# A change to a kernel

A Trainium2 kernel in Tile. Each change is traced through the code before it is run; then its result is given, and at the end why.

## The inputs

From the reference program:

~~~python
D_MODEL = 1024
BATCH = 1
SEQ = 512
DEPTH = 1
HEAD_DIM = 64
RWKV_HEADS = 8
RWKV_WIDTH = RWKV_HEADS * HEAD_DIM
ATT_Q_HEADS = 8
ATT_KV_HEADS = 2
ATT_GROUP = ATT_Q_HEADS // ATT_KV_HEADS
ATT_WIDTH = ATT_Q_HEADS * HEAD_DIM
KV_WIDTH = ATT_KV_HEADS * HEAD_DIM
WINDOW = 128
BLOCK = 128
DECAY_LORA = 32
ICLR_LORA = 32
GATE_LORA = 96
D_FF = 2816
N_BRANCH = 2
RMS_EPS = 1e-6
GN_EPS = 64e-5
RWKV_COLS = 3 * RWKV_WIDTH + DECAY_LORA + ICLR_LORA + GATE_LORA
ATT_COLS = ATT_WIDTH + 2 * KV_WIDTH
GATE_COLS = N_BRANCH * D_MODEL
IN_COLS = RWKV_COLS + ATT_COLS + GATE_COLS
kernel_name = "rwkv7_swa_sink_macaron_hybrid"
_first_inputs = setup_inputs
_narrow_inputs = setup_inputs
~~~

## The kernel

This version passes the check below.

~~~python
from contextlib import ExitStack, contextmanager
from itertools import zip_longest
import concourse.bass as bass
import concourse.tile as tile
from concourse import mybir
from concourse._compat import with_exitstack
from concourse.masks import make_identity
F32 = mybir.dt.float32
F32R = mybir.dt.float32r
U8 = mybir.dt.uint8
AF = mybir.ActivationFunctionType
ALU = mybir.AluOpType
AX = mybir.AxisListType
P = 128
T = 512
RW = 512
D = 1024
KT = D // P
DFF = 2816
FT = DFF // P
HALVES = ((0, 12), (12, 10))
HD = 64
C = 64
NCH = T // C
NB = T // P
DECAY = 0.6065306597126334
RMS_EPS = 1e-6
GN_EPS = 64e-5
NEG = -1.0e30
TINY = 1.0e-24
COL_R, COL_K, COL_V, COL_L = 0, 512, 1024, 1536
COL_Q, COL_AK, COL_AV, COL_GR, COL_GA = 1696, 2208, 2336, 2464, 3488
WU = 512
WB = {"a": (4, 4, 4), "b": (3, 3, 3)}
JOBS = ("k0 r0 v0 K V q0 k1 r1 v1 q1 g0 k2 r2 v2 g1 q2 g2 k3 r3 v3 g3 q3 "
        + " ".join([f"g{c}" for c in range(4, 16)] + [f"b{c}" for c in range(8)])).split()
STEPS = "p0 c p1 w0 a1 p2 w1 a2 p3 a3 w2 w3".split()
RATIO = 1.5
class InOrder:
    def __init__(self, tc, engine):
        self.tc, self.engine = tc, engine
    def __getattr__(self, name):
        f = getattr(self.engine, name)
        return lambda *a, **k: self.tc.keep_in_program_order(f(*a, **k))
class Interleaved:
    def __init__(self, pe, ahead):
        self.pe, self.ahead, self.credit = pe, ahead, 0.0
    def spend(self, ns):
        self.credit += RATIO * ns
        while self.credit > 0:
            d = next(self.ahead, 1e9)
            self.credit = self.credit - d if d < 1e9 else 0.0
    def matmul(self, out, lhsT, rhs, **k):
        self.pe.matmul(out, lhsT=lhsT, rhs=rhs, **k)
        self.spend(4 * max(_free(lhsT), _free(rhs)) / 2.4)
    def transpose(self, out, in_, ident):
        self.pe.transpose(out, in_, ident)
        self.spend(_free(in_) / 2.4)
def _free(a):
    n = 1
    for d in a.shape[1:]:
        n *= d
    return n
@with_exitstack
def hybrid_layer_kernel(
    ctx: ExitStack,
    tc: tile.TileContext,
    x, ffn1_norm, ffn1_w_gate, ffn1_w_up, ffn1_w_down, mix_norm, w_in,
    rwkv_mu, rwkv_w0, rwkv_w_lora_up, rwkv_a0, rwkv_a_lora_up, rwkv_g_lora_up,
    rwkv_k_k, rwkv_k_a, rwkv_r_k, rwkv_ln_w, rwkv_ln_b,
    attn_q_norm, attn_k_norm, attn_sinks,
    w_branch_rwkv, w_branch_attn, w_out,
    ffn2_norm, ffn2_w_gate, ffn2_w_up, ffn2_w_down, final_norm,
    out,
    dbg=None,
):
    nc = tc.nc
    v, s, g, pe, dma = nc.vector, nc.scalar, nc.gpsimd, nc.tensor, nc.sync
    ALLP = slice(0, P)
    const = ctx.enter_context(tc.tile_pool(name="const", bufs=1))
    big = ctx.enter_context(tc.tile_pool(name="big", bufs=1))
    wpool = ctx.enter_context(tc.tile_pool(name="wpool", bufs=4))
    gp = ctx.enter_context(tc.tile_pool(name="gp", bufs=1))
    dram = ctx.enter_context(tc.tile_pool(name="dram", bufs=1, space=bass.MemoryType.DRAM))
    cur = {}
    ps = ctx.enter_context(tc.tile_pool(name="ps", bufs=4, space=bass.MemoryType.PSUM))
    def debug(name, ap):
        if dbg is not None and name in dbg:
            dma.dma_start(out=dbg[name], in_=ap)
    BUFS = {"g": 10, "w": 10, "t": 4, "hl": 4, "sm": 2, "fs": 2, "pt": 2, "AR": 2, "UV": 2, "GT": 2, "X": 2, "Zq": 2, "GI": 2,
            "bv": 2, "qn": 2, "S": 3, "tb": 2, "gt": 1, "xt": 4, "P1": 1, "rq": 2, "rd": 2, "Z": 2, "YT": 2, "h": 24, "mg": 16, "o": 1}
    def slot(tag="g", shape=(P, T), dtype=F32, name=None):
        pool = gp if tag in ("g", "t", "hl", "sm", "fs", "gt") else cur["p"]
        return pool.tile(list(shape), dtype, tag=tag, name=name or tag, bufs=BUFS.get(tag, 1))
    @contextmanager
    def phase(name):
        with tc.tile_pool(name=name, bufs=1) as p_:
            cur["p"] = p_
            yield
    def psmm(st="a"):
        return ps.tile([P, T], F32, tag="mm" + st, name="mm", bufs=1)
    def pssm(st="a"):
        return ps.tile([P, T], F32, tag="sm" + st, name="sm", bufs=3)
    def load_raw(src, nk, nc_, st):
        raw = wpool.tile([P, WU], F32, tag="wr" + st, name="wr", bufs=WB[st][0])
        dma.dma_start(out=raw[:, :nk * nc_].rearrange("p (k c) -> p k c", c=nc_), in_=src)
        return raw
    def split_w(raw, nk, nc_, st):
        n = nk * nc_
        nb = WB[st]
        hi = wpool.tile([P, WU], F32R, tag="wh" + st, name="wh", bufs=nb[1])
        lo = wpool.tile([P, WU], F32R, tag="wl" + st, name="wl", bufs=nb[2])
        s.copy(out=hi[:, :n], in_=raw[:, :n])
        v.tensor_tensor(out=lo[:, :n], in0=raw[:, :n], in1=hi[:, :n].bitcast(F32), op=ALU.subtract)
        return (hi[:, :n].rearrange("p (k c) -> p k c", c=nc_),
                lo[:, :n].rearrange("p (k c) -> p k c", c=nc_))
    def load_cols(w, c0, ncols, k0=0, k1=KT, st="a", raws=None):
        r = []
        view = None if raws else w.rearrange("(k p) c -> p k c", p=P)
        step = WU // ncols
        for k in range(k0, k1, step):
            n = min(step, k1 - k)
            raw = raws.pop(0) if raws else load_raw(view[:, k:k + n, c0:c0 + ncols], n, ncols, st)
            hi, lo = split_w(raw, n, ncols, st)
            r += [(hi[:, i, :], lo[:, i, :]) for i in range(n)]
        return r
    def mm3(acc, lhs, rhs, first=True, last=True):
        n = len(lhs)
        for k in range(n):
            (ah, al), (bh, bl) = lhs[k], rhs[k]
            pe.matmul(acc, lhsT=ah, rhs=bh, start=(first and k == 0), stop=False)
            pe.matmul(acc, lhsT=ah, rhs=bl, start=False, stop=False)
            pe.matmul(acc, lhsT=al, rhs=bh, start=False, stop=(last and k == n - 1))
    def split(src, hi, lo):
        s.copy(out=hi, in_=src)
        v.tensor_tensor(out=lo, in0=src, in1=hi.bitcast(F32), op=ALU.subtract)
    ident = const.tile([P, P], F32, name="ident")
    make_identity(nc, ident)
    ones = const.tile([P, P], F32, name="ones")
    g.memset(ones, 1.0)
    bones = const.tile([P, P], F32, name="bones")
    g.memset(bones, 0.0)
    g.memset(bones[0:HD, 0:HD], 1.0)
    g.memset(bones[HD:P, HD:P], 1.0)
    eps_rms = const.tile([P, 1], F32, name="eps_rms")
    g.memset(eps_rms, RMS_EPS)
    ffn1 = phase("ffn1")
    ffn1.__enter__()
    xv = x[0].rearrange("(b p) d -> p b d", p=P)
    fn1 = slot("fn1", (P, P))
    dma.dma_start(out=fn1[0:KT, :], in_=ffn1_norm[0].rearrange("(n p) -> n p", p=P))
    xtok = []
    first = {}
    def load_x(j):
        t_ = slot("xt", (P, NB, 2 * P))
        dma.dma_start(out=t_, in_=xv[:, :, j * 2 * P:(j + 1) * 2 * P])
        xtok.append(t_)
    def load_first(which, w, u, st):
        view = w.rearrange("(k p) c -> p k c", p=P)
        first.setdefault(which, []).append(load_raw(view[:, 4 * u:4 * u + 4, 0:P], 4, P, st))
    load_x(0)
    load_first("g", ffn1_w_gate[0], 0, "a")
    load_x(1)
    load_first("u", ffn1_w_up[0], 0, "b")
    load_x(2)
    load_x(3)
    load_first("g", ffn1_w_gate[0], 1, "a")
    load_first("u", ffn1_w_up[0], 1, "b")
    vps = pssm()
    pe.transpose(vps[:, 0:KT], fn1[0:KT, :], ident[0:KT, 0:KT])
    fn1c = const.tile([P, KT], F32, name="fn1c")
    v.tensor_copy(out=fn1c, in_=vps[:, 0:KT])
    xT = [slot("g", name="xT") for k in range(KT)]
    x1d = dram.tile([D, T], F32, name="x1d")
    xh = [big.tile([P, T], F32R, name=f"xh{k}") for k in range(KT)]
    xl = [big.tile([P, T], F32R, name=f"xl{k}") for k in range(KT)]
    xhl = list(zip(xh, xl))
    rs = big.tile([P, T], F32, name="rs")
    def gain_split(k, src, gcol):
        a = s.activation(xh[k], src, AF.Copy, scale=gcol)
        return a, v.scalar_tensor_tensor(out=xl[k], in0=src, scalar=gcol, in1=xh[k].bitcast(F32),
                                         op0=ALU.mult, op1=ALU.subtract)
    ssq_acc = {}
    def ssq_add(k, src, e=None):
        sq = slot("t")
        s.activation(sq, src, AF.Square)
        if k == 0:
            ssq_acc["t"] = sq
        else:
            o = slot("t")
            e = e or (v if k in (1, 3, 5, 7) else g)
            e.tensor_tensor(out=o, in0=ssq_acc["t"], in1=sq, op=ALU.add)
            ssq_acc["t"] = o
    def newton(var, y0, o, tag="t", add=None):
        t_ = slot(tag)
        s.activation(t_, y0, AF.Square)
        if add is None:
            v.tensor_tensor(out=t_, in0=var, in1=t_, op=ALU.mult)
        else:
            v.scalar_tensor_tensor(out=t_, in0=var, scalar=add, in1=t_, op0=ALU.add, op1=ALU.mult)
        v.scalar_tensor_tensor(out=o, in0=t_, scalar=-3.0, in1=y0, op0=ALU.add, op1=ALU.mult)
    def rs_finish():
        p_ = pssm()
        pe.matmul(p_, lhsT=ones, rhs=ssq_acc["t"], start=True, stop=True)
        var = slot("t")
        s.activation(var, p_, AF.Identity, scale=1.0 / D, bias=eps_rms)
        y0 = slot("t")
        s.activation(y0, var, AF.Abs_reciprocal_sqrt)
        m_ = slot("t")
        newton(var, y0, m_)
        v.tensor_scalar(out=rs, in0=m_, scalar1=-0.5, scalar2=None, op0=ALU.mult)
    pe, v, s = (InOrder(tc, e) for e in (nc.tensor, nc.vector, nc.scalar))
    pgu = [pssm("a"), pssm("b")]
    wgu = [[], []]
    def first_split(j):
        wgu[j] += load_cols(None, 0, P, 0, 4, st="ab"[j], raws=first["gu"[j]])
    def first_mm(k):
        for j in (0, 1):
            mm3(pgu[j], wgu[j][k:k + 1], xhl[k:k + 1], first=(k == 0), last=(k + 1 == KT))
    for k in range(KT):
        p_ = psmm("ab"[k % 2])
        for b in range(NB):
            pe.transpose(p_[:, b * P:(b + 1) * P], xtok[k // 2][:, b, (k % 2) * P:(k % 2 + 1) * P], ident)
        if k % 2:
            s.copy(out=xT[k], in_=p_)
        else:
            v.tensor_copy(out=xT[k], in_=p_)
        started = gain_split(k, xT[k], fn1c[:, k:k + 1])
        if k in (0, 1, 3, 4):
            first_split(1 - k % 2 if k > 2 else k)
        if k > 1:
            first_mm(k - 2)
        if k == KT - 1:
            nextw = [load_cols(ffn1_w_gate[0], P, P), load_cols(ffn1_w_up[0], P, P, st="b")]
    for k in (KT - 2, KT - 1):
        first_mm(k)
    pe, v, s = nc.tensor, nc.vector, nc.scalar
    later = ExitStack()
    for i_ in started:
        later.enter_context(tc.issue_after(i_.ins))
    for k in range(KT):
        ssq_add(k, xT[k], v)
    rs_finish()
    cen = const.tile([P, HD], F32, name="cen")
    for h in (0, 1):
        v.tensor_scalar(out=cen[h * HD:(h + 1) * HD, :], in0=ident[h * HD:(h + 1) * HD, h * HD:(h + 1) * HD],
                        scalar1=-1.0 / HD, scalar2=None, op0=ALU.add)
    gmask = const.tile([P, 3, C], F32, name="gmask")
    g.memset(gmask, 1.0)
    for h in (0, 1):
        sl = gmask[h * HD:(h + 1) * HD]
        for a_, op_ in ((0, ALU.is_gt), (1, ALU.is_ge)):
            g.affine_select(out=sl[:, a_, :], in_=sl[:, a_, :], compare_op=op_, fill=0.0,
                            base=0, channel_multiplier=-1, pattern=[[1, C]])
    mcur = const.tile([P, P], F32, name="mcur")
    g.memset(mcur, 1.0)
    g.affine_select(out=mcur, in_=mcur, compare_op=ALU.is_ge, fill=0.0, base=0, channel_multiplier=-1,
                    pattern=[[1, P]])
    pprev = const.tile([P, P], U8, name="pprev")
    pf = slot("t")[:, 0:P]
    g.memset(pf, 1.0)
    g.affine_select(out=pf, in_=pf, compare_op=ALU.is_gt, fill=0.0, base=0, channel_multiplier=-1,
                    pattern=[[1, P]])
    v.tensor_copy(out=pprev, in_=pf)
    negs = const.tile([P, 1], F32, name="negs")
    g.memset(negs, NEG)
    smask = const.tile([P, NCH, C], F32, name="smask")
    g.memset(smask, 1.0)
    g.memset(smask[:, :, 0:1], 0.0)
    ctiny = const.tile([P, 1], F32, name="ctiny")
    g.memset(ctiny, -TINY)
    ctiny2 = const.tile([P, 1], F32, name="ctiny2")
    g.memset(ctiny2, TINY)
    eps_gn = const.tile([P, 1], F32, name="eps_gn")
    g.memset(eps_gn, GN_EPS)
    rows = {}
    vin = slot("vin", (P, P))
    g.memset(vin, 0.0)
    pos = 0
    def add_rows(name, ap, n):
        nonlocal pos
        g.dma_start(out=vin[pos:pos + n, 0:ap.shape[-1]], in_=ap)
        rows[name] = pos
        pos += n
    add_rows("mix_norm", mix_norm[0].rearrange("(n p) -> n p", p=P), 8)
    add_rows("ffn2_norm", ffn2_norm[0].rearrange("(n p) -> n p", p=P), 8)
    add_rows("mu", rwkv_mu[0, 0:1664].rearrange("(n p) -> n p", p=P), 13)
    add_rows("mug", rwkv_mu[:, 1600:1696], 1)
    for nm, ap in (("w0", rwkv_w0), ("a0", rwkv_a0), ("k_k", rwkv_k_k), ("k_a", rwkv_k_a),
                   ("ln_w", rwkv_ln_w), ("ln_b", rwkv_ln_b)):
        add_rows(nm, ap[0].rearrange("(n p) -> n p", p=P), 4)
    add_rows("r_k", rwkv_r_k[0].rearrange("(n h) d -> n (h d)", h=2), 4)
    for nm, ap in (("qn", attn_q_norm), ("kn", attn_k_norm)):
        g.dma_start(out=vin[pos:pos + 1, 0:HD], in_=ap)
        g.dma_start(out=vin[pos:pos + 1, HD:P], in_=ap)
        rows[nm] = pos
        pos += 1
    NV = pos
    def ffn_h(wg, wu, f0, nf, ahead=None):
        hh = []
        for f in range(f0, f0 + nf):
            pw = ahead.pop(0) if ahead else None
            if not pw:
                pw = [load_cols(wg, f * P, P), load_cols(wu, f * P, P, st="b")]
            if isinstance(pw[0], list):
                w, pw = pw, [pssm(), pssm("b")]
                for j in (0, 1):
                    mm3(pw[j], w[j], xhl)
            pg, pu = pw
            sg = slot("t")
            v.tensor_tensor(out=sg, in0=pg, in1=rs, op=ALU.mult)
            s.activation(sg, sg, AF.Silu)
            v.tensor_tensor(out=sg, in0=sg, in1=pu, op=ALU.mult)
            h_ = slot("h", dtype=F32R)
            l_ = slot("h", dtype=F32R)
            split(sg, h_, l_)
            hh.append((h_, l_))
        return hh
    rsh = slot("rsh")
    v.tensor_scalar(out=rsh, in0=rs, scalar1=0.5, scalar2=None, op0=ALU.mult)
    for hi_, (f0, nf) in enumerate(HALVES):
        hh = ffn_h(ffn1_w_gate[0], ffn1_w_up[0], f0, nf, [pgu, nextw] if hi_ == 0 else None)
        if hi_ == 0:
            later.close()
            vps = pssm()
            pe.transpose(vps[:, 0:P], vin, ident)
            vec = const.tile([P, NV], F32, name="vec")
            v.tensor_copy(out=vec, in_=vps[:, 0:NV])
            def col(name, i=0):
                return vec[:, rows[name] + i:rows[name] + i + 1]
            mu0 = rows["mu"]
            omu = const.tile([P, 14], F32, name="omu")
            v.tensor_scalar(out=omu, in0=vec[:, mu0:mu0 + 14], scalar1=-1.0, scalar2=1.0, op0=ALU.mult, op1=ALU.add)
            hkk = const.tile([P, 4], F32, name="hkk")
            v.tensor_scalar(out=hkk, in0=vec[:, rows["k_k"]:rows["k_k"] + 4], scalar1=0.5, scalar2=None, op0=ALU.mult)
            omka = const.tile([P, 4], F32, name="omka")
            v.tensor_scalar(out=omka, in0=vec[:, rows["k_a"]:rows["k_a"] + 4], scalar1=-1.0, scalar2=1.0,
                            op0=ALU.mult, op1=ALU.add)
            hlnw = const.tile([P, 4], F32, name="hlnw")
            v.tensor_scalar(out=hlnw, in0=vec[:, rows["ln_w"]:rows["ln_w"] + 4], scalar1=-0.5, scalar2=None, op0=ALU.mult)
            qkg = const.tile([P, 2], F32, name="qkg")
            v.tensor_tensor(out=qkg[:, 0:1], in0=col("qn"), in1=col("kn"), op=ALU.mult)
            v.tensor_scalar(out=qkg[:, 1:2], in0=qkg[:, 0:1], scalar1=-0.5 * HD ** -0.5, scalar2=None, op0=ALU.mult)
            sink = const.tile([P, 8], F32, name="sink")
            g.dma_start(out=sink, in_=attn_sinks.partition_broadcast(P) if len(attn_sinks.shape) == 1
                        else attn_sinks[0].partition_broadcast(P))
        for k in range(KT):
            pd = psmm("ab"[k % 2])
            mm3(pd, load_cols(ffn1_w_down[0], k * P, P, f0, f0 + nf, st="ab"[k % 2]), hh)
            t_ = slot("t")
            v.tensor_tensor(out=t_, in0=pd, in1=rsh, op=ALU.mult)
            v.tensor_tensor(out=xT[k], in0=xT[k], in1=t_, op=ALU.add)
            if hi_ == 1:
                gain_split(k, xT[k], col("mix_norm", k))
                ssq_add(k, xT[k])
                dma.dma_start(out=x1d[k * P:(k + 1) * P, :], in_=xT[k])
                debug(f"x1_{k}", xT[k])
    ffn1.__exit__(None, None, None)
    rs_finish()
    win = w_in[0]
    def evac_shift(p_, mi, o, n=P):
        pt = slot("pt", (P, T + 4))
        g.memset(pt[:, 0:1], 0.0)
        v.tensor_tensor(out=pt[:n, 1:T + 1], in0=p_[:n], in1=rs[:n], op=ALU.mult)
        s.activation(o[:n], pt[:n, 1:T + 1], AF.Copy, scale=omu[:n, mi:mi + 1])
        v.scalar_tensor_tensor(out=o[:n], in0=pt[:n, 0:T], scalar=vec[:n, mu0 + mi:mu0 + mi + 1],
                               in1=o[:n], op0=ALU.mult, op1=ALU.add)
        return o
    mix1 = phase("mix1")
    mix1.__enter__()
    rsc = slot("rsc", (P, 2, NB))
    prs = pssm("b")
    for b in range(NB):
        pe.transpose(prs[:, b * P:(b + 1) * P], rs[:, b * P:(b + 1) * P], ident)
    prv = prs.rearrange("p (b c) -> p b c", c=P)[:, :, 0]
    v.tensor_copy(out=rsc[:, 0, :], in_=prv)
    s.activation(rsc[:, 1, :], prv, AF.Square, scale=HD ** -0.5)
    lor = slot("GT", (P, 4, T), name="lor")
    wlo, glo, l0, l1 = (lor[:, a, :] for a in range(4))
    s.dma_start(out=wlo[0:32, :], in_=rwkv_w_lora_up[0])
    s.dma_start(out=wlo[32:64, :], in_=rwkv_a_lora_up[0])
    s.dma_start(out=glo[0:96, :], in_=rwkv_g_lora_up[0])
    lod = dram.tile([3, RW, T], F32, name="lod")
    lw = load_cols(win, COL_L, 192)
    p0 = pssm()
    mm3(p0, [(a[:, 0:P], b[:, 0:P]) for a, b in lw], xhl)
    evac_shift(p0, 12, l0, HD)
    p1 = pssm("b")
    mm3(p1, [(a[:, HD:HD + P], b[:, HD:HD + P]) for a, b in lw], xhl)
    evac_shift(p1, 13, l1, 96)
    s.activation(l0[0:32], l0[0:32], AF.Tanh)
    s.activation(l1[0:96], l1[0:96], AF.Sigmoid)
    gd = dram.tile([2 * D, T], F32, name="gd")
    COLS = {"k": COL_K, "r": COL_R, "v": COL_V, "q": COL_Q, "K": COL_AK, "V": COL_AV, "g": COL_GR, "b": 0}
    SHIFT = {"k": 4, "r": 0, "v": 8}
    done = {}
    def finish(what, p_):
        c, i = what[0], int(what[1:] or 0)
        if c == "b":
            t_ = slot("g")
            dma.dma_start(out=t_, in_=gd[(KT + i) * P:(KT + i + 1) * P, :])
            s.activation(t_, t_, AF.Sigmoid)
            v.tensor_tensor(out=t_, in0=t_, in1=p_, op=ALU.mult)
            m2s.append(t_)
            return
        if c in SHIFT:
            o = evac_shift(p_, SHIFT[c] + i, slot("g"))
        elif c == "q":
            o = slot("w", name="qn")
            s.copy(out=o, in_=p_)
        else:
            o = slot("gt" if c == "g" else "w")
            v.tensor_tensor(out=o, in0=p_, in1=rs, op=ALU.mult)
            if c == "g":
                dma.dma_start(out=gd[i * P:(i + 1) * P, :], in_=o)
        done[what] = o
    ys = {}
    yas = []
    m2s = []
    atts_done = []
    def dense_stream():
        units = [(j, u) for j in range(len(JOBS)) for u in ((0,) if JOBS[j][0] == "b" else (0, 1))]
        ws = []
        for n, (j, u) in enumerate(units):
            while len(ws) <= min(n + 2, len(units) - 1):
                j2, u2 = units[len(ws)]
                c, i = JOBS[j2][0], int(JOBS[j2][1:] or 0)
                ws.append(load_cols(w_branch_attn[0] if c == "b" else win, COLS[c] + i * P, P, 4 * u2, 4 * u2 + 4,
                                    st="ab"[j2 % 2]))
            c = JOBS[j][0]
            if u == 0:
                p_ = psmm("ab"[j % 2])
            if c == "b" and not yas:
                while not atts_done:
                    yield 1e9
                load_yas()
            last = u == (0 if c == "b" else 1)
            for k in range(4):
                mm3(p_, ws[n][k:k + 1], (yas if c == "b" else xhl)[4 * u + k:4 * u + k + 1], first=(u + k == 0),
                    last=(last and k == 3))
                yield 640.0
            if last:
                finish(JOBS[j], p_)
                yield 0.0
    def load_yas():
        for i in range(4):
            o = slot("t")
            dma.dma_start(out=o, in_=yd_[(4 + i) * P:(5 + i) * P, :])
            h_, l_ = (slot("w", dtype=F32R, name="yas") for _ in (0, 1))
            split(o, h_, l_)
            yas.append((h_, l_))
    dense = dense_stream()
    sp = Interleaved(pe, dense)
    def need(what):
        while what not in done:
            next(dense)
        return done.pop(what)
    st = [None] * 4
    for i in range(4):
        cs = slice(i * P, (i + 1) * P)
        for kind, (w_, l_, k0, k1) in enumerate(((wlo, l0, 0, 32), (wlo, l0, 32, 64), (glo, l1, 0, 96))):
            pz = pssm()
            sp.matmul(pz, lhsT=w_[k0:k1, cs], rhs=l_[k0:k1], start=True, stop=True)
            o = slot("g")
            if kind == 2:
                s.copy(out=o, in_=pz)
            else:
                s.activation(o, pz, AF.Sigmoid, bias=col(("w0", "a0")[kind], i))
            dma.dma_start(out=lod[kind, cs, :], in_=o)
    P1s = [slot("P1", (P, NCH, C))]
    for a_ in P1s:
        g.memset(a_, 0.0)
    def lod_load(kind, i):
        o = slot("g")
        dma.dma_start(out=o, in_=lod[kind, i * P:(i + 1) * P, :])
        return o
    yd_ = dram.tile([D, T], F32, name="yd_")
    def prep(i, km, rm, vm):
        sg = lod_load(0, i)
        av = lod_load(1, i)
        AR = slot("AR", (P, NCH, 2, C))
        c3 = lambda ap: ap.rearrange("p (n c) -> p n c", c=C)
        sc = slot("g")
        v.tensor_tensor_scan(out=sc, data0=smask.rearrange("p n c -> p (n c)"), data1=sg, initial=0.0,
                             op0=ALU.mult, op1=ALU.add)
        eM = slot("hl", (P, NCH))
        s.activation(eM, c3(sc)[:, :, 31], AF.Exp, scale=-DECAY)
        dc = slot("g")
        v.tensor_tensor(out=c3(dc), in0=c3(sc), in1=c3(sc)[:, :, 31:32].broadcast_to([P, NCH, C]),
                        op=ALU.subtract)
        v.tensor_tensor(out=sg, in0=dc, in1=sg, op=ALU.subtract)
        E1, E2, E3 = sg, sc, dc
        s.activation(E1, sg, AF.Exp, scale=-DECAY)
        s.activation(E2, dc, AF.Exp, scale=-DECAY)
        s.activation(E3, dc, AF.Exp, scale=DECAY)
        q = slot("hl", (P, NCH), name="qn")
        v.tensor_tensor(out=q[:, 0:NCH - 1], in0=eM[:, 1:NCH], in1=c3(E2)[:, 0:NCH - 1, C - 1], op=ALU.mult)
        sq = slot("t")
        s.activation(sq, km, AF.Square, scale=col("k_k", i))
        pss = pssm()
        sp.matmul(pss, lhsT=bones, rhs=sq, start=True, stop=True)
        var = slot("t")
        s.activation(var, pss, AF.Relu, bias=ctiny)
        y0 = slot("t")
        s.activation(y0, var, AF.Abs_reciprocal_sqrt, bias=ctiny2)
        m_ = slot("t")
        newton(var, y0, m_, add=TINY)
        nkk = slot("t")
        v.scalar_tensor_tensor(out=nkk, in0=km, scalar=hkk[:, i:i + 1], in1=m_, op0=ALU.mult, op1=ALU.mult)
        v.tensor_tensor(out=AR[:, :, 0, :], in0=c3(nkk), in1=c3(E1), op=ALU.mult)
        BK = slot("BK", (P, NCH, 3, C))
        v.scalar_tensor_tensor(out=nkk, in0=nkk, scalar=-1.0, in1=av, op0=ALU.mult, op1=ALU.mult)
        v.tensor_tensor(out=BK[:, :, 1, :], in0=c3(nkk), in1=c3(E3), op=ALU.mult)
        s.activation(av, av, AF.Identity, scale=col("k_a", i), bias=omka[:, i:i + 1])
        v.tensor_tensor(out=km, in0=km, in1=av, op=ALU.mult)
        v.tensor_tensor(out=BK[:, :, 0, :], in0=c3(km), in1=c3(E3), op=ALU.mult)
        s.copy(out=BK[:, :, 2, :], in_=BK[:, :, 0, :])
        v.tensor_tensor(out=AR[:, :, 1, :], in0=c3(rm), in1=c3(E2), op=ALU.mult)
        v.scalar_tensor_tensor(out=rm, in0=rm, scalar=col("r_k", i), in1=km, op0=ALU.mult, op1=ALU.mult)
        pb = pssm()
        sp.matmul(pb, lhsT=bones, rhs=rm, start=True, stop=True)
        bv = slot("bv")
        v.tensor_tensor(out=bv, in0=pb, in1=vm, op=ALU.mult)
        GT = slot("GT", (P, NCH, 2, 192))
        gm = gmask.rearrange("p a c -> p (a c)").unsqueeze(1).broadcast_to([P, 2, 192])
        for n in range(0, NCH, 2):
            for h, lo_ in ((0, 1), (1, 0)):
                hs = slice(h * HD, (h + 1) * HD)
                pg = pssm()[:, 0:384].rearrange("p (m c) -> p m c", m=2)
                for m in (0, 1):
                    bk = BK[hs, n + m, lo_:lo_ + 2, :]
                    sp.matmul(pg[:, m, 0:2 * C], lhsT=bk, rhs=AR[hs, n + m, :, :], start=True, stop=True)
                    sp.transpose(pg[:, m, 2 * C:3 * C], bk.rearrange("p a c -> p (a c)"), ident[hs, hs])
                v.tensor_tensor(out=GT[:, n:n + 2, h, :], in0=pg, in1=gm, op=ALU.mult)
        pvv = pssm()
        for n in range(NCH):
            ns = slice(n * C, (n + 1) * C)
            sp.matmul(pvv[HD:P, ns], lhsT=vm[0:HD, ns], rhs=cen[0:HD, :], start=True, stop=True)
            sp.matmul(pvv[0:HD, ns], lhsT=vm[HD:P, ns], rhs=cen[HD:P, :], start=True, stop=True)
        UV = slot("UV", (P, NCH, 2, C))
        s.copy(out=UV[HD:P, :, 0, :], in_=c3(pvv)[HD:P])
        v.tensor_copy(out=UV[0:HD, :, 1, :], in_=c3(pvv)[0:HD])
        return dict(AR=AR, GT=GT, UV=UV, q=q, bv=bv)
    def blocks(t, b, i, j):
        base = t[:, i * b:(i + 1) * b, j * b:(j + 1) * b]
        ap = [list(q_) for q_ in base.ap]
        return bass.AP(tensor=base.tensor, offset=base.offset, ap=[ap[0], [2 * b * 17, 8 // b], ap[1], ap[2]])
    def bmm(o, a_, b_, pr, n, b):
        pv_ = pr[:, 0:n * b ** 3].rearrange("p (m s c u) -> p m s c u", m=n, s=b, c=b)
        sh = [HD, b, b, b]
        for m in range(n):
            v.tensor_tensor(out=pv_[:, m], in0=a_[:, m].unsqueeze(2).broadcast_to(sh),
                            in1=b_[:, m].rearrange("p u c -> p c u").unsqueeze(1).broadcast_to(sh), op=ALU.mult)
        v.tensor_reduce(out=o, in_=pv_, axis=AX.X, op=ALU.add)
    def solve(st):
        GT = st["GT"]
        GI = slot("GI", (P, NCH, C))
        g.memset(GI, 0.0)
        U = slot("U", (HD, 16, 16))
        Y = slot("Y", (HD, 16, 16))
        Yf = Y.rearrange("p s u -> p (s u)")
        Uf = U.rearrange("p s u -> p (s u)")
        g.memset(Y, 0.0)
        g.memset(Yf[:, 0:256:17], 1.0)
        ud = dram.tile([2, HD, NCH, HD], F32, name="ud", bufs=2)
        yd = dram.tile([HD, 16, 16], F32, name="yd", bufs=2)
        for h in (0, 1):
            dma.dma_start(out=ud[h], in_=GT[h * HD:(h + 1) * HD, :, h, 0:HD])
        bl = [(h, d) for h in (0, 1) for d in range(4)]
        for h, d in bl:
            p0 = h * 32 + d * 8
            dma.dma_start(out=U[p0:p0 + 8],
                          in_=ud[h, d * 16:(d + 1) * 16, :, d * 16:(d + 1) * 16].rearrange("s n u -> n s u"))
        v.tensor_copy(out=Yf[:, 1:256:34], in_=Uf[:, 1:256:34])
        for b in (2, 4, 8):
            pr = slot("pr", (HD, 512))
            V = slot("V", (HD, 64))[:, 0:8 * b].rearrange("p (m s c) -> p m s c", s=b, c=b)
            bmm(V, blocks(Y, b, 0, 0), blocks(U, b, 0, 1), pr, 8 // b, b)
            bmm(blocks(Y, b, 0, 1), V, blocks(Y, b, 1, 1), pr, 8 // b, b)
        dma.dma_start(out=yd, in_=Y)
        for h, d in bl:
            p0 = h * 32 + d * 8
            r0 = h * HD + d * 16
            dma.dma_start(out=GI[r0:r0 + 16, :, d * 16:(d + 1) * 16], in_=yd[p0:p0 + 8].rearrange("n s c -> s n c"))
        st["GI"] = GI
    def wkv(i, st, sx="a"):
        AR, GT, UV, GI, q = st["AR"], st["GT"], st["UV"], st["GI"], st["q"]
        HS = (slice(0, HD), slice(HD, P))
        OS = (slice(HD, P), slice(0, HD))
        YT = slot("YT", (P, NCH, C))
        v.transpose(YT, GI)
        half = lambda t, j: t.rearrange("p n (d e c) -> p n d e c", d=2, e=2)[:, :, :, j, :]
        YTh, GIh, P1 = half(YT, 0), half(GI, 1), P1s[0]
        p1 = pssm(sx)[:, 0:256].rearrange("p (n d c) -> p n d c", d=2, c=16)
        for n in range(NCH):
            for h in (0, 1):
                sp.matmul(p1[HS[h], n], lhsT=GT[HS[h], n, h, 0:C], rhs=YTh[HS[h], n], start=True, stop=True)
        P1h = half(P1, 0)
        for d in (0, 1):
            s.copy(out=P1h[:, :, d, :], in_=p1[:, :, d, :])
        p2 = pssm(sx)[:, 0:256].rearrange("p (n d c) -> p n d c", d=2, c=16)
        for n in range(NCH):
            for h in (0, 1):
                sp.matmul(p2[HS[h], n], lhsT=P1[HS[h], n, :], rhs=GIh[HS[h], n], start=True, stop=True)
        v.tensor_tensor(out=GIh, in0=p2, in1=GIh, op=ALU.add)
        Y1T = slot("YT")
        Y1Tv = Y1T[:, 0:256].rearrange("p (n c) -> p n c", c=32)
        v.transpose(Y1Tv[0:32], GI[0:32, :, 0:32])
        v.transpose(Y1Tv[64:96], GI[64:96, :, 0:32])
        p1 = pssm(sx)
        for n in range(NCH):
            for h in (0, 1):
                r0 = h * HD
                sp.matmul(p1[r0:r0 + HD, n * 32:(n + 1) * 32], lhsT=GT[r0:r0 + 32, n, h, 0:64],
                          rhs=Y1Tv[r0:r0 + 32, n, :], start=True, stop=True)
        P1 = slot("YT")
        s.copy(out=P1[:, 0:256], in_=p1[:, 0:256])
        p2 = pssm(sx)
        for n in range(NCH):
            for h in (0, 1):
                r0 = h * HD
                sp.matmul(p2[r0:r0 + 32, n * 32:(n + 1) * 32], lhsT=P1[r0 + 32:r0 + HD, n * 32:(n + 1) * 32],
                          rhs=GI[r0 + 32:r0 + HD, n, 32:64], start=True, stop=True)
        p2v = p2[:, 0:256].rearrange("p (n c) -> p n c", c=32)
        v.tensor_copy(out=GI[0:32, :, 32:64], in_=p2v[0:32])
        s.copy(out=GI[64:96, :, 32:64], in_=p2v[64:96])
        for h in (0, 1):
            g.tensor_copy(out=GT[HS[h], :, h, 0:C], in_=AR[HS[h], :, 0, :])
        py = pssm(sx)
        yield
        for n in range(NCH):
            ns = slice(n * C, (n + 1) * C)
            last = n == NCH - 1
            pc = pssm(sx)
            px, pu, pz = (pc[:, j * C:(j + 1) * C] for j in range(3))
            for h in (0, 1):
                ks_ = slice(0, P) if n else OS[h]
                sp.matmul(px[HS[h]], lhsT=GT[ks_, n, h, 0:C], rhs=UV[ks_, n, h, :], start=True, stop=True)
            X = slot("X", (P, C))
            s.copy(out=X, in_=px)
            if n > 0:
                if not last:
                    Zq = slot("Zq", (P, C))
                    for h in (0, 1):
                        g.tensor_scalar(out=Zq[HS[h]], in0=UV[HS[h], n, h, :], scalar1=q[HS[h], n:n + 1], scalar2=None,
                                        op0=ALU.mult)
                for h in (0, 1):
                    sp.matmul(py[HS[h], ns], lhsT=UV[HS[h], n, h, :], rhs=AR[HS[h], n, 1, :], start=True, stop=False)
            for h in (0, 1):
                sp.matmul(pu[HS[h]], lhsT=GI[HS[h], n, :], rhs=X[HS[h]], start=True, stop=True)
            v.tensor_copy(out=UV[HS[0], n, 0, :], in_=pu[HS[0]])
            s.copy(out=UV[HS[1], n, 1, :], in_=pu[HS[1]])
            if not last:
                for h in (0, 1):
                    sp.matmul(pz[HS[h]], lhsT=GT[:, n, h, 2 * C:3 * C], rhs=UV[:, n, h, :], start=True, stop=True)
                for h in (0, 1):
                    if n == 0:
                        v.tensor_scalar(out=UV[HS[h], 1, h, :], in0=pz[HS[h]], scalar1=q[HS[h], 0:1], scalar2=None,
                                        op0=ALU.mult)
                    else:
                        v.scalar_tensor_tensor(out=UV[HS[h], n + 1, h, :], in0=pz[HS[h]], scalar=q[HS[h], n:n + 1],
                                               in1=Zq[HS[h]], op0=ALU.mult, op1=ALU.add)
            for h in (0, 1):
                sp.matmul(py[HS[h], ns], lhsT=UV[:, n, h, :], rhs=GT[:, n, h, C:2 * C], start=(n == 0), stop=True)
            yield
        gl = lod_load(2, i)
        ysb = slot("o")
        s.copy(out=ysb, in_=py)
        sq = slot("t")
        s.activation(sq, py, AF.Square)
        pv_ = pssm(sx)
        sp.matmul(pv_, lhsT=bones, rhs=sq, start=True, stop=True)
        var = slot("t")
        s.activation(var, pv_, AF.Identity, scale=1.0 / HD, bias=eps_gn)
        y0 = slot("t")
        s.activation(y0, var, AF.Abs_reciprocal_sqrt)
        m_ = slot("t")
        newton(var, y0, m_)
        v.tensor_tensor(out=ysb, in0=ysb, in1=m_, op=ALU.mult)
        v.tensor_scalar(out=ysb, in0=ysb, scalar1=hlnw[:, i:i + 1], scalar2=col("ln_b", i),
                        op0=ALU.mult, op1=ALU.add)
        v.tensor_tensor(out=ysb, in0=ysb, in1=st["bv"], op=ALU.add)
        v.tensor_tensor(out=ysb, in0=ysb, in1=gl, op=ALU.mult)
        debug(f"yr{i}", ysb)
        if i < 3:
            dma.dma_start(out=yd_[i * P:(i + 1) * P, :], in_=ysb)
        ys[i] = ysb
    def qk_norm(x_, gcol, o):
        sq = slot("w", name="tb")
        s.activation(sq, x_, AF.Square)
        pss = pssm("b")
        sp.matmul(pss, lhsT=bones, rhs=sq, start=True, stop=True)
        var = slot("w", name="tb")
        s.activation(var, pss, AF.Identity, scale=1.0 / HD, bias=eps_rms)
        y0 = slot("w", name="tb")
        s.activation(y0, var, AF.Abs_reciprocal_sqrt)
        newton(var, y0, y0, "w")
        v.scalar_tensor_tensor(out=o, in0=x_, scalar=gcol, in1=y0, op0=ALU.mult, op1=ALU.mult)
    def att_kv(kraw, vT):
        kn = kraw
        qk_norm(kraw, qkg[:, 1:2], kn)
        ks = slot("w", name="ks")
        for h in (0, 1):
            dma.dma_start(out=ks[h * HD:(h + 1) * HD, :], in_=kn[(1 - h) * HD:(2 - h) * HD, :])
        pvt = pssm("b")
        for b in range(NB):
            sp.transpose(pvt[:, b * P:(b + 1) * P], vT[:, b * P:(b + 1) * P], ident)
        vtok = slot("w", name="vtok")
        s.copy(out=vtok, in_=pvt)
        vtv = vtok.rearrange("p (b c) -> p b c", c=P)
        return (kn, ks), vtv
    def att_q(qr):
        sq = slot("w", name="tb")
        s.activation(sq, qr, AF.Square)
        pq = pssm("b")[:, 0:2 * NB].rearrange("p (b h) -> p b h", h=2)
        for b in range(NB):
            sp.matmul(pq[:, b, :], lhsT=sq[:, b * P:(b + 1) * P], rhs=bones[:, 0:P:HD], start=True, stop=True)
        rq = slot("rq", (P, 4, NB, 2))
        var, y0, t0, o = (rq[:, j] for j in range(4))
        v.tensor_tensor(out=var, in0=pq, in1=rsc[:, 1, :].unsqueeze(2).broadcast_to([P, NB, 2]), op=ALU.mult)
        v.tensor_scalar(out=var, in0=var, scalar1=RMS_EPS, scalar2=None, op0=ALU.add)
        s.activation(y0, var, AF.Abs_reciprocal_sqrt)
        v.tensor_tensor(out=t0, in0=y0, in1=y0, op=ALU.mult)
        v.tensor_tensor(out=t0, in0=t0, in1=var, op=ALU.mult)
        v.tensor_scalar(out=t0, in0=t0, scalar1=-0.5, scalar2=1.5, op0=ALU.mult, op1=ALU.add)
        v.tensor_tensor(out=o, in0=t0, in1=y0, op=ALU.mult)
        v.tensor_tensor(out=o, in0=o, in1=rsc[:, 0, :].unsqueeze(2).broadcast_to([P, NB, 2]), op=ALU.mult)
        return qr, o
    def att(i, q_, kd, vtv):
        qn, rq = q_
        kv = i // 2
        po = pssm("b")
        for h in (0, 1):
            hq = 2 * i + h
            hs = slice(h * HD, (h + 1) * HD)
            S = slot("w", name="S")
            Sv = S.rearrange("p (b c) -> p b c", c=P)
            for b2 in (0, 1):
                pS = pssm("b")
                pSv = pS.rearrange("p (b a c) -> p b a c", b=2, a=2)
                for bb in (0, 1):
                    b = 2 * b2 + bb
                    qs = qn[hs, b * P:(b + 1) * P]
                    if b == 0:
                        sp.matmul(pSv[:, 0, 1, :], lhsT=qs, rhs=kd[(kv + h) % 2][hs, 0:P], start=True, stop=True)
                    else:
                        sp.matmul(pSv[:, bb, :, :], lhsT=qs, rhs=kd[(kv + h) % 2][hs, (b - 1) * P:(b + 1) * P],
                                  start=True, stop=True)
                s.copy(out=Sv[:, 2 * b2:2 * b2 + 2, :], in_=pSv[:, :, 1, :])
                for bb in (0, 1):
                    b = 2 * b2 + bb
                    v.copy_predicated(out=Sv[:, b, :], mask=pprev, data=negs.broadcast_to([P, P]) if b == 0 else pSv[:, bb, 0, :])
            sm = slot("sm", (P, 4, 8))
            mx, nm, es, dn = (sm[:, a, 0:4] for a in range(4))
            v.tensor_reduce(out=mx, in_=Sv, axis=AX.X, op=ALU.max)
            v.tensor_tensor(out=mx, in0=mx, in1=rq[:, :, h], op=ALU.mult)
            v.tensor_scalar(out=nm, in0=mx, scalar1=sink[:, hq:hq + 1], scalar2=-1.0, op0=ALU.max, op1=ALU.mult)
            for b in range(NB):
                s.activation(Sv[:, b, :], Sv[:, b, :], AF.Exp, scale=rq[:, b, h:h + 1], bias=nm[:, b:b + 1],
                             accum_out=dn[:, b:b + 1])
            s.activation(es, nm, AF.Exp, bias=sink[:, hq:hq + 1])
            v.tensor_tensor(out=dn, in0=dn, in1=es, op=ALU.add)
            v.reciprocal(out=dn, in_=dn)
            v.tensor_tensor(out=Sv, in0=Sv, in1=dn.unsqueeze(2).broadcast_to([P, NB, P]), op=ALU.mult)
            pT = pssm("b")
            for b in range(NB):
                sp.transpose(pT[:, b * P:(b + 1) * P], Sv[:, b, :], ident)
            pTv = pT.rearrange("p (b c) -> p b c", c=P)
            Pc, Pp = slot("w", name="Pc"), slot("w", name="Pp")
            v.tensor_tensor(out=Pc.rearrange("p (b c) -> p b c", c=P), in0=pTv,
                            in1=mcur.unsqueeze(1).broadcast_to([P, NB, P]), op=ALU.mult)
            v.tensor_tensor(out=Pp[:, 0:3 * P], in0=pT[:, P:4 * P], in1=Pc[:, P:4 * P], op=ALU.subtract)
            for b in range(NB):
                bs = slice(b * P, (b + 1) * P)
                sp.matmul(po[hs, bs], lhsT=vtv[:, b, kv * HD:(kv + 1) * HD], rhs=Pc[:, bs],
                          start=True, stop=(b == 0))
                if b > 0:
                    sp.matmul(po[hs, bs], lhsT=vtv[:, b - 1, kv * HD:(kv + 1) * HD], rhs=Pp[:, (b - 1) * P:b * P],
                              start=False, stop=True)
        o = slot("w", name="ya")
        s.copy(out=o, in_=po)
        dma.dma_start(out=yd_[(4 + i) * P:(5 + i) * P, :], in_=o)
        debug(f"ya{i}", o)
    for what in STEPS:
        i = int(what[1:] or 0)
        if what[0] == "p":
            st[i] = prep(i, *(need(c + str(i)) for c in "krv"))
            solve(st[i])
        elif what[0] == "w":
            if i < 2:
                for _ in wkv(i, st[i]):
                    pass
            elif i == 3:
                for _ in zip_longest(wkv(2, st[2]), wkv(3, st[3], "b")):
                    pass
        else:
            if what == "c":
                kvs = att_kv(need("K"), need("V"))
            att(i, att_q(need(f"q{i}")), *kvs)
            if i == 3:
                atts_done.append(True)
    for _ in dense:
        pass
    for i in range(4):
        o = ys.get(i)
        if i < 3:
            o = slot("t")
            dma.dma_start(out=o, in_=yd_[i * P:(i + 1) * P, :])
        split(o, xh[i], xl[i])
    mix1.__exit__(None, None, None)
    with phase("mix2"):
        mg = []
        for k in range(KT):
            m1 = slot("g")
            dma.dma_start(out=m1, in_=gd[k * P:(k + 1) * P, :])
            s.activation(m1, m1, AF.Sigmoid)
            sx = "ab"[k % 2]
            pr_ = psmm(sx)
            mm3(pr_, load_cols(w_branch_rwkv[0], k * P, P, 0, 4, st=sx), xhl[0:4])
            v.tensor_tensor(out=m1, in0=m1, in1=pr_, op=ALU.mult)
            v.tensor_tensor(out=m1, in0=m1, in1=m2s[k], op=ALU.add)
            h_ = slot("mg", dtype=F32R)
            l_ = slot("mg", dtype=F32R)
            split(m1, h_, l_)
            mg.append((h_, l_))
        acc = [[slot("g", name="acc") for _ in (0, 1)] for b in range(NB)]
        for k in range(KT):
            p_ = psmm("ab"[k % 2])
            mm3(p_, load_cols(w_out[0], k * P, P, st="ab"[k % 2]), mg)
            xk = slot("t")
            dma.dma_start(out=xk, in_=x1d[k * P:(k + 1) * P, :])
            v.tensor_tensor(out=xk, in0=xk, in1=p_, op=ALU.add)
            debug(f"x2_{k}", xk)
            gain_split(k, xk, col("ffn2_norm", k))
            ssq_add(k, xk)
            pt_ = pssm()
            for b in range(NB):
                pe.transpose(pt_[:, b * P:(b + 1) * P], xk[:, b * P:(b + 1) * P], ident)
            for b in range(NB):
                s.copy(out=acc[b][k // 4][:, (k % 4) * P:(k % 4 + 1) * P], in_=pt_[:, b * P:(b + 1) * P])
    rs_finish()
    prc = pssm()
    for b in range(NB):
        pe.transpose(prc[:, b * P:(b + 1) * P], rs[:, b * P:(b + 1) * P], ident)
    rcol = const.tile([P, NB], F32, name="rcol")
    v.tensor_scalar(out=rcol, in0=prc.rearrange("p (b c) -> p b c", c=P)[:, :, 0], scalar1=0.5, scalar2=None,
                    op0=ALU.mult)
    ffn2 = phase("ffn2")
    ffn2.__enter__()
    fnb = slot("fnb", (P, D))
    s.dma_start(out=fnb, in_=final_norm[0].partition_broadcast(P))
    fs = const.tile([P, NB, 8], F32, name="fs")
    ov = out[0].rearrange("(b p) d -> p b d", p=P)
    for hi_, (f0, nf) in enumerate(HALVES):
        hh = ffn_h(ffn2_w_gate[0], ffn2_w_up[0], f0, nf)
        for dh in (0, 1):
            wd = []
            for f in range(nf):
                wd += load_cols(ffn2_w_down[0], dh * 512, 512, f0 + f, f0 + f + 1, st="ab"[f % 2])
            pds = ([psmm(), psmm("b"), pssm(), pssm("b")] if dh == 0
                   else [pssm(), pssm("b"), pssm(), pssm("b")])
            end = hi_ == 1 and dh == 1
            nt = 6 if end else 0
            def down(f, b):
                bs = slice(b * P, (b + 1) * P)
                mm3(pds[b], [(a[:, bs], c[:, bs]) for a, c in hh[f:f + 1]], wd[f:f + 1],
                    first=(f == 0), last=(f + 1 == nf))
            for f in range(nf - nt):
                for b in range(NB):
                    down(f, b)
            for b in range(NB):
                for f in range(nf - nt, nf):
                    down(f, b)
                a_ = acc[b][dh]
                v.scalar_tensor_tensor(out=a_, in0=pds[b], scalar=rcol[:, b:b + 1], in1=a_, op0=ALU.mult, op1=ALU.add)
                if hi_ == 1 and dh == 0:
                    j_ = slot("t")
                    s.activation(j_, a_, AF.Square, scale=1.0 / 32, accum_out=fs[:, b, 0:1])
                    v.tensor_scalar(out=fs[:, b, 1:2], in0=fs[:, b, 0:1], scalar1=RMS_EPS, scalar2=None, op0=ALU.add)
                    v.tensor_tensor(out=a_, in0=a_, in1=fnb[:, 0:512], op=ALU.mult)
                if end:
                    m0, m1, y0, va, t0, t1, r_ = (fs[:, b, j:j + 1] for j in range(1, 8))
                    j_ = slot("t")
                    s.activation(j_, a_, AF.Square, scale=1.0 / 32, accum_out=m1)
                    s.activation(y0, m1, AF.Abs_reciprocal_sqrt, bias=m0)
                    v.tensor_tensor(out=va, in0=m1, in1=m0, op=ALU.add)
                    v.tensor_scalar(out=t0, in0=y0, scalar1=y0, scalar2=va, op0=ALU.mult, op1=ALU.mult)
                    v.tensor_scalar(out=t1, in0=t0, scalar1=-0.5, scalar2=1.5, op0=ALU.mult, op1=ALU.add)
                    v.tensor_tensor(out=r_, in0=t1, in1=y0, op=ALU.mult)
                    s.activation(acc[b][0], acc[b][0], AF.Copy, scale=r_)
                    s.dma_start(out=ov[:, b, 0:512], in_=acc[b][0])
                    v.scalar_tensor_tensor(out=a_, in0=a_, scalar=r_, in1=fnb[:, 512:1024], op0=ALU.mult, op1=ALU.mult)
                    dma.dma_start(out=ov[:, b, 512:1024], in_=a_)
    ffn2.__exit__(None, None, None)
_INS = ["x", "ffn1_norm", "ffn1_w_gate", "ffn1_w_up", "ffn1_w_down", "mix_norm", "w_in", "rwkv_mu", "rwkv_w0",
        "rwkv_w_lora_up", "rwkv_a0", "rwkv_a_lora_up", "rwkv_g_lora_up", "rwkv_k_k", "rwkv_k_a", "rwkv_r_k",
        "rwkv_ln_w", "rwkv_ln_b", "attn_q_norm", "attn_k_norm", "attn_sinks", "w_branch_rwkv", "w_branch_attn",
        "w_out", "ffn2_norm", "ffn2_w_gate", "ffn2_w_up", "ffn2_w_down", "final_norm"]
_OUTS = [((1, 512, 1024), "float32")]
def kernel(**inputs):
    import numpy as _np
    import concourse.bacc as _bacc
    import concourse.tile as _tile
    from concourse import mybir as _mybir
    from concourse.bass_utils import run_bass_kernel_spmd as _run
    nc = _bacc.Bacc("TRN2", target_bir_lowering=False, num_devices=1)
    arrays, args = {}, []
    for name in _INS:
        a = _np.ascontiguousarray(inputs[name])
        arrays[f"in_{name}_dram"] = a
        args.append(nc.dram_tensor(f"in_{name}_dram", a.shape, _mybir.dt.from_np(a.dtype), kind="ExternalInput").ap())
    for i, (shape, dtype) in enumerate(_OUTS):
        dt = _mybir.dt.from_np(_np.dtype(dtype))
        args.append(nc.dram_tensor(f"out_{i}_dram", shape, dt, kind="ExternalOutput").ap())
    with _tile.TileContext(nc) as tc:
        hybrid_layer_kernel(tc, *args)
    r = _run(nc, [arrays], core_ids=[0])
    got = tuple(r.results[0][f"out_{i}_dram"] for i in range(len(_OUTS)))
    return got[0]
~~~

## The check

Each version is built for the chip and then run in the instruction-level simulator with its race detector on. The run must end, and the outputs must be finite and agree with the reference within bounds. A version can fail by a data race, a semaphore race, a deadlock, NaN or inf, wrong values, a read of memory that it has not written, or a refusal by the build. The simulator fills memory that was never written with NaN and refuses most reads of bytes that still belong to an earlier tile. Tile gives a tile its slot at its first write; tiles of one tag take their slots in the order in which the code first writes them, while other ready work may be reordered; a deadlock over slots is found when the kernel is built.

## Change 1, to the kernel above

~~~diff
--- before.py
+++ after.py
@@ -245,11 +245,11 @@
     for h in (0, 1):
         v.tensor_scalar(out=cen[h * HD:(h + 1) * HD, :], in0=ident[h * HD:(h + 1) * HD, h * HD:(h + 1) * HD],
                         scalar1=-1.0 / HD, scalar2=None, op0=ALU.add)
-    gmask = const.tile([P, 3, C], F32, name="gmask")
+    gmask = const.tile([P, 6, C], F32, name="gmask")
     g.memset(gmask, 1.0)
     for h in (0, 1):
         sl = gmask[h * HD:(h + 1) * HD]
-        for a_, op_ in ((0, ALU.is_gt), (1, ALU.is_ge)):
+        for a_, op_ in ((0, ALU.is_gt), (1, ALU.is_gt), (2, ALU.is_ge), (3, ALU.is_ge)):
             g.affine_select(out=sl[:, a_, :], in_=sl[:, a_, :], compare_op=op_, fill=0.0,
                             base=0, channel_multiplier=-1, pattern=[[1, C]])
     mcur = const.tile([P, P], F32, name="mcur")
@@ -508,30 +508,30 @@
         nkk = slot("t")
         v.scalar_tensor_tensor(out=nkk, in0=km, scalar=hkk[:, i:i + 1], in1=m_, op0=ALU.mult, op1=ALU.mult)
         v.tensor_tensor(out=AR[:, :, 0, :], in0=c3(nkk), in1=c3(E1), op=ALU.mult)
-        BK = slot("BK", (P, NCH, 3, C))
+        BK = slot("BK", (P, NCH, 2, C))
+        HS = (slice(0, HD), slice(HD, P))
         v.scalar_tensor_tensor(out=nkk, in0=nkk, scalar=-1.0, in1=av, op0=ALU.mult, op1=ALU.mult)
-        v.tensor_tensor(out=BK[:, :, 1, :], in0=c3(nkk), in1=c3(E3), op=ALU.mult)
+        for h in (0, 1):
+            v.tensor_tensor(out=BK[HS[h], :, h, :], in0=c3(nkk)[HS[h]], in1=c3(E3)[HS[h]], op=ALU.mult)
         s.activation(av, av, AF.Identity, scale=col("k_a", i), bias=omka[:, i:i + 1])
         v.tensor_tensor(out=km, in0=km, in1=av, op=ALU.mult)
-        v.tensor_tensor(out=BK[:, :, 0, :], in0=c3(km), in1=c3(E3), op=ALU.mult)
-        s.copy(out=BK[:, :, 2, :], in_=BK[:, :, 0, :])
+        for h in (0, 1):
+            v.tensor_tensor(out=BK[HS[h], :, 1 - h, :], in0=c3(km)[HS[h]], in1=c3(E3)[HS[h]], op=ALU.mult)
         v.tensor_tensor(out=AR[:, :, 1, :], in0=c3(rm), in1=c3(E2), op=ALU.mult)
         v.scalar_tensor_tensor(out=rm, in0=rm, scalar=col("r_k", i), in1=km, op0=ALU.mult, op1=ALU.mult)
         pb = pssm()
         sp.matmul(pb, lhsT=bones, rhs=rm, start=True, stop=True)
         bv = slot("bv")
         v.tensor_tensor(out=bv, in0=pb, in1=vm, op=ALU.mult)
-        GT = slot("GT", (P, NCH, 2, 192))
-        gm = gmask.rearrange("p a c -> p (a c)").unsqueeze(1).broadcast_to([P, 2, 192])
-        for n in range(0, NCH, 2):
-            for h, lo_ in ((0, 1), (1, 0)):
-                hs = slice(h * HD, (h + 1) * HD)
-                pg = pssm()[:, 0:384].rearrange("p (m c) -> p m c", m=2)
+        GT = slot("GT", (P, NCH // 2, 2, 6, C))
+        for n in range(NCH // 2):
+            for h in (0, 1):
+                pg = pssm()[:, 0:6 * C].rearrange("p (a c) -> p a c", c=C)
                 for m in (0, 1):
-                    bk = BK[hs, n + m, lo_:lo_ + 2, :]
-                    sp.matmul(pg[:, m, 0:2 * C], lhsT=bk, rhs=AR[hs, n + m, :, :], start=True, stop=True)
-                    sp.transpose(pg[:, m, 2 * C:3 * C], bk.rearrange("p a c -> p (a c)"), ident[hs, hs])
-                v.tensor_tensor(out=GT[:, n:n + 2, h, :], in0=pg, in1=gm, op=ALU.mult)
+                    sp.matmul(pg[:, m:4:2, :], lhsT=BK[HS[h], 2 * n + m, :, :],
+                              rhs=AR[HS[h], 2 * n + m, :, :], start=True, stop=True)
+                sp.transpose(pg[:, 4:6, :], BK[:, 2 * n + h, :, :].rearrange("p a c -> p (a c)"), ident)
+                v.tensor_tensor(out=GT[:, n, h, :, :], in0=pg, in1=gmask, op=ALU.mult)
         pvv = pssm()
         for n in range(NCH):
             ns = slice(n * C, (n + 1) * C)
@@ -565,7 +565,7 @@
         ud = dram.tile([2, HD, NCH, HD], F32, name="ud", bufs=2)
         yd = dram.tile([HD, 16, 16], F32, name="yd", bufs=2)
         for h in (0, 1):
-            dma.dma_start(out=ud[h], in_=GT[h * HD:(h + 1) * HD, :, h, 0:HD])
+            dma.dma_start(out=ud[h].rearrange("p (n m) c -> p n m c", m=2), in_=GT[h * HD:(h + 1) * HD, :, h, 0:2, :])
         bl = [(h, d) for h in (0, 1) for d in range(4)]
         for h, d in bl:
             p0 = h * 32 + d * 8
@@ -594,7 +594,7 @@
         p1 = pssm(sx)[:, 0:256].rearrange("p (n d c) -> p n d c", d=2, c=16)
         for n in range(NCH):
             for h in (0, 1):
-                sp.matmul(p1[HS[h], n], lhsT=GT[HS[h], n, h, 0:C], rhs=YTh[HS[h], n], start=True, stop=True)
+                sp.matmul(p1[HS[h], n], lhsT=GT[HS[h], n // 2, h, n % 2, :], rhs=YTh[HS[h], n], start=True, stop=True)
         P1h = half(P1, 0)
         for d in (0, 1):
             s.copy(out=P1h[:, :, d, :], in_=p1[:, :, d, :])
@@ -611,7 +611,7 @@
         for n in range(NCH):
             for h in (0, 1):
                 r0 = h * HD
-                sp.matmul(p1[r0:r0 + HD, n * 32:(n + 1) * 32], lhsT=GT[r0:r0 + 32, n, h, 0:64],
+                sp.matmul(p1[r0:r0 + HD, n * 32:(n + 1) * 32], lhsT=GT[r0:r0 + 32, n // 2, h, n % 2, :],
                           rhs=Y1Tv[r0:r0 + 32, n, :], start=True, stop=True)
         P1 = slot("YT")
         s.copy(out=P1[:, 0:256], in_=p1[:, 0:256])
@@ -625,7 +625,7 @@
         v.tensor_copy(out=GI[0:32, :, 32:64], in_=p2v[0:32])
         s.copy(out=GI[64:96, :, 32:64], in_=p2v[64:96])
         for h in (0, 1):
-            g.tensor_copy(out=GT[HS[h], :, h, 0:C], in_=AR[HS[h], :, 0, :])
+            g.tensor_copy(out=GT[HS[h], :, h, 0:2, :], in_=AR[HS[h], :, 0, :].rearrange("p (n m) c -> p n m c", m=2))
         py = pssm(sx)
         yield
         for n in range(NCH):
@@ -635,7 +635,7 @@
             px, pu, pz = (pc[:, j * C:(j + 1) * C] for j in range(3))
             for h in (0, 1):
                 ks_ = slice(0, P) if n else OS[h]
-                sp.matmul(px[HS[h]], lhsT=GT[ks_, n, h, 0:C], rhs=UV[ks_, n, h, :], start=True, stop=True)
+                sp.matmul(px[HS[h]], lhsT=GT[ks_, n // 2, h, n % 2, :], rhs=UV[ks_, n, h, :], start=True, stop=True)
             X = slot("X", (P, C))
             s.copy(out=X, in_=px)
             if n > 0:
@@ -652,7 +652,7 @@
             s.copy(out=UV[HS[1], n, 1, :], in_=pu[HS[1]])
             if not last:
                 for h in (0, 1):
-                    sp.matmul(pz[HS[h]], lhsT=GT[:, n, h, 2 * C:3 * C], rhs=UV[:, n, h, :], start=True, stop=True)
+                    sp.matmul(pz[HS[h]], lhsT=GT[:, n // 2, n % 2, 4 + h, :], rhs=UV[:, n, h, :], start=True, stop=True)
                 for h in (0, 1):
                     if n == 0:
                         v.tensor_scalar(out=UV[HS[h], 1, h, :], in0=pz[HS[h]], scalar1=q[HS[h], 0:1], scalar2=None,
@@ -661,7 +661,7 @@
                         v.scalar_tensor_tensor(out=UV[HS[h], n + 1, h, :], in0=pz[HS[h]], scalar=q[HS[h], n:n + 1],
                                                in1=Zq[HS[h]], op0=ALU.mult, op1=ALU.add)
             for h in (0, 1):
-                sp.matmul(py[HS[h], ns], lhsT=UV[:, n, h, :], rhs=GT[:, n, h, C:2 * C], start=(n == 0), stop=True)
+                sp.matmul(py[HS[h], ns], lhsT=UV[:, n, h, :], rhs=GT[:, n // 2, h, 2 + n % 2, :], start=(n == 0), stop=True)
             yield
         gl = lod_load(2, i)
         ysb = slot("o")
~~~

### Trace

1. The hunks, in order.
- `gmask` grows from [P,3,C] to [P,6,C]; blocks 0,1 get `is_gt`, blocks 2,3 get `is_ge`, blocks 4,5 stay 1.0.
- `prep`: `BK` shrinks to (P,NCH,2,C), is written per head half, and loses the ScalarE copy. `GT` becomes (P,4,2,6,64). The matmul output is `pg[:, m:4:2, :]`. One 128×128 transpose per `pg` (tag `sma`) replaces two 64-row ones.
- `solve`: the `ud[h]` DMA reads `GT[.., :, h, 0:2, :]`.
- `wkv`: six indexings of `GT` change, namely two `p1` matmuls, the GpSimd copy, `px`, `pz` and `py`.

2. Space. Old `GT`: 8·2·192·4 = 12288 bytes per partition. New: 4·2·6·64·4 = 12288. `lor` on the same tag is 8192. `BK` drops from 6144 to 4096, and `gmask` grows 768 bytes in `const`, which also lives through the ffn phases. The total cannot be formed reliably; the growth is small. `pg` is 384 fp32, 1536 bytes, inside one bank.

3. `BK` contents. Call B = nkk·E3 and K = km·E3. Old: slots (K,B,K); head 0 took 1:3 = (B,K), head 1 took 0:2 = (K,B). New: h=0 writes B to `BK[0:64,:,0]` and K to `BK[0:64,:,1]`; h=1 writes B to `BK[64:128,:,1]` and K to `BK[64:128,:,0]`. That is (B,K) and (K,B) again, with all four quarters written. In each new VectorE op both SBUF inputs carry `[HS[h]]`, so they start in the same quadrant. B is still taken before `km` is scaled, K after. The removed copy fed only slot 2, which no longer exists.

4. Matmul into `pg`. `lhsT` is [64,2,64], giving 128 output partitions; `rhs` is [64,2,64], giving 128 columns. For m=0 `0:4:2` is blocks 0 and 2 (columns 0–63, 128–191); for m=1 blocks 1 and 3 (64–127, 192–255). So block m holds the A part of chunk 2n+m, and block 2+m holds the R part. The mask is strict on 0,1 and inclusive on 2,3, as old blocks 0 and 1 were. Is a strided output legal? The Trainium skill, PSUM — Partial Sum Buffer, states that a strided output sets bits only on the columns it addresses, so such outputs run; `p1[HS[h], n]` aside, the shape [128,2,64] matches `rhs`. Each matmul has `start=True`, which clears bits and not data, and nothing accumulates. Blocks 0 and 2 survive the m=1 matmul and the transpose.

5. The transpose. Input `BK[:, 2n+h]` is [128 partitions, (a c)=128]; output element [p, j] = in[j, p], j over 0–127, in blocks 4:6. Block 4 is channels of head 0, with partitions 0–63 = slot 0 = B and 64–127 = K. Block 5 is channels of head 1, with partitions 0–63 = K and 64–127 = B. These equal the old per-head transposes. They are stored at `GT[:, n, h, 4+head]` for chunk 2n+h, so here the h index is chunk parity. The reader is `GT[:, n // 2, n % 2, 4 + h, :]`: chunk 0 → [0,0], chunk 3 → [1,1], chunk 6 (last used) → [3,0]. The indices agree. All six blocks of `pg` are written before the mask multiply, and `GT[:, n, h]` is covered for n 0–3, h 0–1.

6. Transpose output shape. `pg[:, 4:6, :]` is [128,2,64], contiguous over columns 256–383, while the input is flattened to [128,128]. The old output was two-dimensional. The dtype is fp32 in and out, so the paired-slot rule for narrow transposes does not apply. The builder's shape check on `transpose` is not printed. The element count 128 agrees with `ident`.

7. TensorE neighbours in one bank. Old: for a given `pg`, both matmuls and both transposes used partitions `hs`, 64 rows, one row tile. New: two matmuls of 64 rows at row 0 (h=0) or row 64 (h=1), then a transpose of 128 rows at row 0, all into the same PSUM tile, on all four quadrants. Do these count as different row tiles writing one bank? The same skill page states that different row tiles may not access one bank at the same time, that software must synchronise them, and that the collision was measured between row tiles of one tiling mode. For h=1 the sequence is tile (row 64, 64 rows) and then (row 0, 128 rows). Tile gives two TensorE instructions queue order only, and no semaphore lies between them. The `Interleaved.spend` calls may insert dense matmuls between them, but not on every trip.

8. Can they overlap? The Trainium skill, TensorE: Matmul & The Clock Gate, states that tiles run concurrently when their row groups differ, and that matmuls start and end in program order. The 64-row matmul at row 64 occupies row groups 2,3; the transpose occupies 0–3. The masks intersect, so these are not disjoint row tiles of one mode: the full-array instruction is the only tile of its mode. The h=0 case intersects on groups 0,1. The same transition exists in `py`, where `lhsT=UV[HS[h], n, h, :]` (64 rows) is followed by `lhsT=UV[:, n, h, :]` on the same partitions of the bank, though with other matmuls between. Likely the overlap of row groups is what serialises the pair, and the columns (0–255 against 256–383) are disjoint.

9. `solve` DMA. Source `GT[64 partitions, 4, h, 0:2, 64]` has runs of 128 contiguous elements, with a step of 768 inside the partition row. Destination `ud[h]` viewed as p, n, m, c has chunk = 2n+m, and block m of pair n is chunk 2n+m. Partitions `h*HD` hold B rows (B at 0–63 for h=0, at 64–127 for h=1), as before. No element is named twice.

10. `wkv` reads. `GT[HS[h], n//2, h, n%2]`: n=0 → [0,h,0], n=5 → [2,h,1], n=7 → [3,h,1], each the A block of that chunk, 64 wide. The 32-row version is the same block, replacing `0:64`. `py` reads block 2 + n%2, so n=7 → [3,h,3], the R part of chunk 7.

11. GpSimd copy. It writes `GT[HS[h], :, h, 0:2, :]`, shape [64,4,2,64], from `AR[HS[h], :, 0, :]` split as (n m) with steps 256, 128, 1. Both operands are SBUF with three free dims. It touches only blocks 0,1 on the head's own partitions, so blocks 4,5 under index h stay intact for `pz`. Tile orders it after the `p1` matmuls and the `ud` DMA that read those bytes, and before `px`.

12. Slots. There are eight `pssm()` tiles in the loop as before (4×2), each released by its VectorE multiply. The tag order is unchanged, so no new slot wait arises.

13. Weighing. Every index traced to the same data as in the old layout, and every read has a prior writer. The riskiest new access is the full-array transpose into the bank just written by a 64-row tile; it is closed by `BK[:, 2 * n + h, :, :]` spanning all 128 rows, the only tile of its mode. Smaller risks are the three-dimensional transpose output and 768 more bytes in `const`. The forecast is a pass.

Verdict before the run: it passes the check (chance of passing: 66 in 100).

### Result

The version passed the check.

## Why change 1 passed

A near version failed with a data race:

~~~text
PsumBankConflict: PSUM bank conflict (core 0): PE WRITE(sm_3427) and the earlier PE WRITE(sm_3427) both use PSUM bank 2, partitions 0-31, and nothing orders them: the earlier instruction is PE instruction #1833 and engine PE is only synchronized with PE instructions through #1805. PSUM collision: two Tensor Engine matmuls from different row tiles (stationary operands at SBUF partitions 0 and 64, tiling mode 64x128) write the same PSUM bank quadrant (partitions 0-127 and 0-127) without ordering. The PE array runs different row tiles of one tiling mode concurrently; on trn2 this is NRT error 1004 (PSUM_COLLISION) at 4 or more fp32 columns per matmul and silently wrong sums at 1-2 columns.
[cut]
~~~

From that version to this one (the hunks that bear on the fault; 8 others are left out):

~~~diff
--- before.py
+++ after.py
@@ -524,12 +524,13 @@
         bv = slot("bv")
         v.tensor_tensor(out=bv, in0=pb, in1=vm, op=ALU.mult)
-        GT = slot("GT", (P, NCH, 6, C))
-        for n in range(NCH):
-            pg = pssm()[:, 0:6 * C]
+        GT = slot("GT", (P, NCH // 2, 2, 6, C))
+        for n in range(NCH // 2):
             for h in (0, 1):
-                sp.matmul(pg[:, 2 * h * C:2 * (h + 1) * C], lhsT=BK[HS[h], n, :, :], rhs=AR[HS[h], n, :, :], start=True,
-                          stop=True)
-            sp.transpose(pg[:, 4 * C:6 * C], BK[:, n, :, :].rearrange("p a c -> p (a c)"), ident)
-            v.tensor_tensor(out=GT[:, n, :, :], in0=pg.rearrange("p (a c) -> p a c", c=C), in1=gmask, op=ALU.mult)
+                pg = pssm()[:, 0:6 * C].rearrange("p (a c) -> p a c", c=C)
+                for m in (0, 1):
+                    sp.matmul(pg[:, m:4:2, :], lhsT=BK[HS[h], 2 * n + m, :, :],
+                              rhs=AR[HS[h], 2 * n + m, :, :], start=True, stop=True)
+                sp.transpose(pg[:, 4:6, :], BK[:, 2 * n + h, :, :].rearrange("p a c -> p (a c)"), ident)
+                v.tensor_tensor(out=GT[:, n, h, :, :], in0=pg, in1=gmask, op=ALU.mult)
         pvv = pssm()
         for n in range(NCH):
~~~

The risk is the `pg` loop in `prep`. Each score matmul has a 64-row stationary `BK[HS[h], ..., :, :]` with 128 columns, so it writes all 128 partitions of its bank.

The deciding rule is in the Trainium skill, PSUM — Partial Sum Buffer: different row tiles of one tiling mode must not write one bank and quadrant unsynchronised. The message agrees.

The near version took `pg = pssm()[:, 0:6 * C]` outside `for h in (0, 1)`, so the h=0 and h=1 matmuls shared one tile. The message names no lines, but stationaries at partitions 0 and 64, mode 64x128, both writing partitions 0-127 of `sm_3427`, fit only that pair among the printed writers of `sm` tiles. Their columns were disjoint (0–127, 128–255), which did not help.

This version moves `pg = pssm()` inside `for h`. A tile now receives two chunks of one head, from one row tile, and the other head gets another tile and bank. The `n // 2`, `n % 2` indices follow from that regrouping. The unchanged `pvv` matmuls also mix row tiles in one bank, but write different halves, `pvv[HD:P, ns]` and `pvv[0:HD, ns]`.

The 128-row transpose into the same `pg` raised no conflict in the simulator; on a chip it is not run.

The trace in hindsight. Step 7 holds the deciding fact, that both matmuls of a `pg` sit at one row position, but it never named `pg = pssm()` inside `for h` as the protecting line. Step 8's "overlap of row groups is what serialises the pair" was inferred, not stated by a skill page; the simulator accepted the pair, and the chip is not run. Its disjoint columns protect nothing, as the near version shows. Step 6 rested on the unprinted `transpose` shape check and step 2 formed no space total; the build settled both, along with the strided output of step 4.

To carry over. When a change regroups 64-row matmuls into shared PSUM tiles, list for each tile the stationary's start partition and the output partitions. Two row tiles of one tiling mode that write the same quadrants with nothing ordering them need separate PSUM tiles, even at disjoint columns.
